# A change to a kernel

A Trainium2 kernel in raw Bass. Each change is traced through the code before it is run; then its result is given, and at the end why.

## The inputs

From the reference program:

~~~python
D_MODEL = 1024
BATCH = 1
SEQ = 256
DEPTH = 2
N_MIXERS = 2
D_FF = 4 * D_MODEL
NORM_EPS = 1e-6
GLA_HEADS = 4
GLA_DK = D_MODEL // 2 // GLA_HEADS
GLA_DV = D_MODEL // GLA_HEADS
GLA_GATE_RANK = 16
GLA_TAU = 16.0
GLA_CHUNK = 64
GLA_IN = 2 * GLA_HEADS * GLA_DK + 2 * D_MODEL + GLA_GATE_RANK
DIFF_HEADS = 8
DIFF_DH = D_MODEL // DIFF_HEADS // 2
DIFF_DV = 2 * DIFF_DH
DIFF_IN = 3 * D_MODEL
ROPE_THETA = 500000.0
ROPE_DIM = DIFF_DH // 4
Q_BLOCK = 128
N_GLA = (DEPTH + 1) // 2
N_DIFF = DEPTH // 2
EPS = 1e-6
BLOCK = 128
RET_HEADS = D_MODEL // 256
RET_DK = 256
RET_DV = 2 * RET_DK
RET_QK = RET_HEADS * RET_DK
RET_V = RET_HEADS * RET_DV
RET_IN = 2 * RET_QK + 2 * RET_V
ROPE_BASE = 10000.0
SB_HEADS = D_MODEL // 64
SB_DH = 64
SB_IN = 3 * SB_HEADS * SB_DH
D_FF_2 = 2816
CONV_W = 3
_drawn_inputs = setup_inputs
def setup_inputs(seed=0):
    out = dict(first_inputs(seed))
    for name, value in second_inputs(seed + 1).items():
        if name != "x":
            out[name + "_2"] = value
    return out
def setup_inputs(seed=0):
    import zlib
    import numpy as np
    out = dict(_drawn_inputs(seed))
    spreads = {}
    factors = {'gla_b_a': 3.28,
     'gla_b_r': 8.0,
     'gla_norm_g': 3.488,
     'diff_subln_g': 3.161,
     'sb_norm_2': 5.107,
     'ffn_norm_2': 3.095,
     'ffn_conv_b_2': 3.135,
     'final_norm_2': 2.82}
    for name, (base, spread) in spreads.items():
        noise = np.random.default_rng([zlib.crc32(name.encode()), seed]).standard_normal(out[name].shape)
        drawn = base * np.exp(spread * noise) if base else spread * noise
        out[name] = __import__('jax').numpy.asarray(drawn.astype(out[name].dtype))
    for name, factor in factors.items():
        out[name] = (out[name] * factor).astype(out[name].dtype)
    return out
~~~

## The kernel

This version passes the check below. Parts that the changes do not touch are left out, as marked.

~~~python
import math
import numpy as np
import concourse.bass as bass
from concourse import mybir
from contextlib import ExitStack
P = 128
T = 256
TT = T // P
D = 1024
KT = D // P
DEPTH = 2
F_MLP = 4 * D
EPS = 1e-6
GH_, GDK, GDV, GCH = 4, 128, 256, 64
GRANK, GTAU = 16, 16.0
DH_, DDH, DDV = 8, 64, 128
ROPE_DIM, ROPE_THETA = 16, 500000.0
# ... lines 18 to 22 left out
NSLOT = 4
CHUNK = 2048
LAMBDA_INIT = 0.8 - 0.6 * math.exp(-0.3)
NEG = -2.0 ** 100
# ... lines 27 to 47 left out
ADA_RING = 4
# ... lines 49 to 60 left out
S_CAUS = S_SCAN + T
# ... lines 62 to 64 left out
S_INVF = S_NO + P
S_ONE = S_INVF + ROPE_DIM // 2
S_HALF = S_ONE + 1
NSHP = S_HALF + 8
NRETC = 2 * T + RH_ * 3 * P
class Count:
    def __init__(self, sem):
        self.sem, self.n = sem, 0
    def inc(self, instruction):
# ... lines 74 to 76 left out
def build(nc, x_d, pos_d, stream_d, ada_d, cols_d, shp_d, retc_d, wa_d, wa2_d, br_d, gng_d, lam_d, sub_d,
# ... lines 78 to 83 left out
    with ctx:
        def sb(name, shape, dt=f32):
            return ctx.enter_context(nc.sbuf_tensor(name, shape, dt))
        def sem(name):
            return ctx.enter_context(nc.semaphore(name))
        raw = sb("raw", [P, NSLOT, CHUNK])
        w_hi = sb("w_hi", [P, NSLOT, CHUNK], f32r)
        w_lo = sb("w_lo", [P, NSLOT, CHUNK], f32r)
        x = sb("x", [P, TT, D])
        h_hi = sb("h_hi", [P, KT, T], f32r)
        h_lo = sb("h_lo", [P, KT, T], f32r)
        row = sb("row", [P, D])
        acc = sb("acc", [P, D])
        ada_offset = nc.sbuf_base
        ada = sb("ada", [P, ADA_RING, D])
        cols = sb("cols", [P, NCOL])
        shp = sb("shp", [P, NSHP])
        mod = sb("mod", [P, ADA_PARTS * KT])
        gsc = sb("gsc", [P, 4 * KT])
        csil = sb("csil", [P, KT])
# ... lines 104 to 116 left out
        def at(name, word, shape, dt=f32):
            return nc.alloc_sbuf_tensor_at(name, [P, *shape], dt, offset=A0 + 4 * word)
        xn = at("xn", 0, [TT, D])
        h32 = at("h32", 2048, [KT, T])
        nd = at("nd", 4096, [TT, P])
        sq_out = at("sq_out", 4352, [TT, D])
        g_eb = at("g_eb", 0, [GH_, T])
        g_en = at("g_en", 1024, [GH_, T])
        g_es = at("g_es", 2048, [GH_, T])
        g_q = at("g_q", 3072, [GH_, TT, 2, P])
        g_ki = at("g_ki", 5120, [GH_, T])
        g_ks = at("g_ks", 6144, [GH_, T])
        g_w2 = at("g_w2", 6144, [GH_ * GDK])
        g_a = at("g_a", 6656, [T])
# ... lines 131 to 136 stand in the diff
        g_t = at("g_t", 10240, [GH_, T])
        g_b = at("g_b", 11264, [GH_, T])
        g_kst = at("g_kst", 11264, [GH_, TT, P])
        g_sm = at("g_sm", 0, [GH_, TT, P])
        g_st = at("g_st", 1024, [2, 3, GDV])
        g_o = at("g_o", 5120, [TT, D])
        m_r = at("m_r", 4096, [2, 512])
        m_sq = at("m_sq", 5120, [2, 512])
# ... lines 145 to 149 left out
        d_q = at("d_q", 0, [TT, D])
        d_k = at("d_k", 2048, [TT, D])
        d_v = at("d_v", 4096, [TT, D])
# ... lines 153 to 159 left out
        d_o = at("d_o", 10240, [TT, D])
# ... lines 161 to 176 left out
        s_k = at("s_k", 2048, [KT, T])
        s_v = at("s_v", 4096, [TT, D])
        s_b = at("s_b", 6144, [3, 2, 2, 3 * P])
        ps = ctx.enter_context(nc.psum_tensor("ps", [P, 8, 512], f32))
        ident = shp[:, S_ID:S_ID + P]
        raw_in = [sem(f"raw_in{i}") for i in range(NSLOT)]
        hi_done = [sem(f"hi_done{i}") for i in range(NSLOT)]
        lo_done = [sem(f"lo_done{i}") for i in range(NSLOT)]
# ... lines 185 to 191 stand in the diff
        shp_in = sem("shp_in")
        x_in = sem("x_in")
        small_in = sem("small_in")
        retc_in = sem("retc_in")
        fg_in = sem("fg_in")
        fn_in = sem("fn_in")
        out_in = sem("out_in")
        csil_done = sem("csil_done")
# ... lines 200 to 268 left out
        mask_done = sem("mask_done")
# ... lines 270 to 302 left out
        def slot_visit(c):
            return c if isinstance(c, tuple) else (c % NSLOT, c // NSLOT)
# ... lines 305 to 307 left out
        def ffn_chunk(c0, g, part):
            if part == 2:
                return c0 + 3 * GROUPS - 1 if g == GROUPS - 1 else ffn_chunk(c0, g + 1, 1) + 1
            return c0 + (part if g == 0 else 3 * g - 1 + part)
        def d_bank(h):
            return (2, 4, 6)[h % 3]
        def s_bank(p):
            return (2, 4, 6)[p % 3]
        def bcast(ap, n):
            k = ap.shape[1]
            return ap.rearrange("p (o k) -> p o k", o=1).to_broadcast([P, n, k])
        @block.sync
        def _(sp):
            sp.dma_start(cols[:, :], cols_d).then_inc(cols_in, 16)
# ... lines 322 to 330 stand in the diff
                for s in range(NSLOT):
                    sp.wait_ge(lo_done[s], i)
                    sp.dma_start(raw[:, s, :], stream_d[bass.ds((i * NSLOT + s) * P, P), :]).then_inc(raw_in[s], 16)
            for c in range(NCHUNK - NCHUNK % NSLOT, NCHUNK):
                s, v = slot_visit(c)
                sp.wait_ge(lo_done[s], v)
                sp.dma_start(raw[:, s, :], stream_d[c * P:(c + 1) * P, :]).then_inc(raw_in[s], 16)
            for t in range(TT):
                sp.wait_ge(fin_done, 1 + t)
                sp.dma_start(out_d[t * P:(t + 1) * P, :], xn[:, t, :]).then_inc(out_in, 16)
            sp.wait_ge(out_in, 16 * TT)
        @block.gpsimd
        def _(pool):
# ... lines 344 to 347 left out
            def inverse_rms(out, sums, n, width):
                pc.inc(pool.tensor_scalar(sums, sums, 1.0 / width, EPS, ALU.mult, ALU.add))
                pool.wait_ge(pool_chain, pc.n)
                return pool.tensor_tensor(out, sums, shp[:, S_HALF:S_HALF + n], ALU.pow)
            def norm(k):
                pool.wait_ge(mean_done, k + 1)
                pool.tensor_tensor(rstd[:, 0:TT], ssq[:, 4:6], shp[:, S_HALF:S_HALF + TT], ALU.pow)\
                    .then_inc(rstd_done, 1)
            def ada_load(s):
                pool.wait_ge(ada_step, s - ADA_RING + 1)
# ... lines 358 to 363 stand in the diff
            pool.memset(g_q[:, :, :, :, :], 0.0).then_inc(qzero, 1)
            for s in range(2 * KT + ADA_RING, 5 * KT):
                ada_load(s)
            for h in range(GH_):
                pool.wait_ge(gsq_done, 2 * h + 2)
                inverse_rms(stat[:, 1, 2 * h:2 * h + 2], stat[:, 0, 2 * h:2 * h + 2], 2, GDV).then_inc(grs_done, 1)
            norm(1)
            with pool.Fori(0, MLP_BODIES) as i:
                for k in range(KT):
                    pool.wait_ge(ada_step, i * KT + (5 * KT + k - ADA_RING + 1))
                    pool.dma_start(ada[:, k % ADA_RING, :], ada_d[bass.ds((i * KT + (5 * KT + k)) * P, P), :])\
                        .then_inc(ada_more[k % ADA_RING], 16)
            norm(2)
            for s in range(8 * KT, 11 * KT + ADA_RING):
# ... lines 378 to 381 left out
            for s in range(11 * KT + ADA_RING, ADA_STEPS):
                ada_load(s)
            norm(3)
            pool.wait_ge(ada_step, ADA_STEPS)
            pool.dma_start(retc[:, :], retc_d).then_inc(retc_in, 16)
            pool.wait_ge(ada_mm, ADA_PARTS)
            pool.dma_start(acc[:, :], fg_d).then_inc(fg_in, 16)
            norm(4)
            norm(5)
            pool.dma_start(acc[:, :], fn_d).then_inc(fn_in, 16)
# ... lines 392 to 394 left out
            for k in range(6, 10):
                norm(k)
        @block.scalar
        def _(act):
            ac = Count(act_chain)
            def hi(c):
                if not isinstance(c, tuple) and c >= NCHUNK:
                    return
                s, v = slot_visit(c)
                act.wait_ge(raw_in[s], v * 16 + 16)
                if isinstance(c, tuple) or v:
                    act.wait_ge(used[s], v)
                act.activation(w_hi[:, s, :], raw[:, s, :], ACT.Copy).then_inc(hi_done[s], 1)
            def squares(k, x_count, dst=sq_out):
                for n in range(4):
                    t, half = n // 2, n % 2
# ... lines 411 to 414 left out
                    part = slice(half * 512, (half + 1) * 512)
                    act.activation(dst[:, t, part], x[:, t, part], ACT.Square, scale=D ** -0.5,
                                   accum_out=ssq[:, 2 * half + t:2 * half + t + 1]).then_inc(ssq_done, 1)
            def norm(k, x_count, stage, late, scale_col, bias_col):
                squares(k, x_count)
                hi(late)
                norm_rows(stage, scale_col, bias_col)
# ... lines 422 to 429 left out
            def split_stage(stage, dst):
                for b in range(4):
                    act.wait_ge(tr_done, 4 * stage + b + 1)
                    act.activation(dst[:, 2 * b:2 * b + 2, :].rearrange("p k t -> p (k t)"), ps[:, 4 + b, :],
                                   ACT.Copy).then_inc(hh_done, 1)
            def read_y(y, dst, scale=1.0, func=ACT.Copy):
# ... lines 436 to 439 left out
            def gate_row(g):
                act.wait_ge(gate_mm, g + 1)
                for j in range(2):
                    last = act.activation(row[:, j * 512:(j + 1) * 512], ps[:, 6 + j, :], ACT.Copy, scale=-1.0)
                last.then_inc(gate_done, 1)
            act.wait_ge(cols_in, 16)
            act.activation(csil[:, :], cols[:, COL_C:COL_C + KT], ACT.Silu).then_inc(csil_done, 1)
            act.wait_ge(x_in, 16)
            squares(0, None, xn)
# ... lines 449 to 463 stand in the diff
            act.activation(g_t[:, :, :], g_t[:, :, :], ACT.Ln, bias=shp[:, S_ONE:S_ONE + 1]).then_inc(ln_done, 1)
            hi(C_GV + 4)
            hi(C_GV + 5)
            act.wait_ge(rel_done, 1)
            act.activation(g_eb[:, :, :], g_b[:, :, :], ACT.Exp, scale=1.0 / GTAU)
            act.activation(g_en[:, :, :], g_b[:, :, :], ACT.Exp, scale=-1.0 / GTAU)
            act.activation(el[:, :], g_b[:, :, :].rearrange("p h (c j) -> p (h c) j", j=GCH)[:, :, GCH - 1],
                           ACT.Exp, scale=1.0 / GTAU)
            act.activation(g_es[:, :, :], g_t[:, :, :], ACT.Exp, scale=1.0 / GTAU).then_inc(eb_done, 1)
            hi(C_GV + 6)
            read_y(Y_GV, g_v)
            for c in range(C_GV + 3, C_GR + 2):
                hi(c + 4)
            for b in range(2):
                act.wait_ge(kt_mm, b + 1)
                act.activation(g_kst[:, 2 * b:2 * b + 2, :, :].rearrange("p h t k -> p (h t k)"), ps[:, 6 + b, :],
                               ACT.Copy).then_inc(kst_done, 1)
            for c in range(C_GR + 2, C_GO):
                hi(c + 4)
# ... lines 483 to 493 left out
            for c in range(C_GO, C_GO + 3):
                hi(c + 4)
            gate_row(0)
            act.wait_ge(gsc_done, 2)
            norm(1, X_GLA, TR_N1, C_GO + 7, lambda kt: gsc[:, KT + kt:KT + kt + 1],
                 lambda kt: mod[:, SH_C * KT + kt:SH_C * KT + kt + 1])
            def mlp(layer, c0):
# ... lines 501 to 510 left out
                hi(c0 + 4)
                unit(B + 1, 1, False, c0 + 1)
                hi(c0 + 5)
                hi(c0 + 6)
                with act.Fori(0, MLP_BODIES) as it:
                    for j in range(MLP_UNROLL):
                        c = c0 + 3 + 2 * j
                        unit(it * MLP_UNROLL + (B + 2 + j), j % 2, True, (c % NSLOT, it * 2 + c // NSLOT))
                        for c in (c + 4, c + 5):
                            hi((c % NSLOT, it * 2 + c // NSLOT))
                c = c0 + 7 + 2 * MLP_UNROLL * MLP_BODIES
                for i in range(2 + MLP_UNROLL * MLP_BODIES, UNITS):
                    unit(B + i, i % 2, True, c - 4)
                    hi(c)
                    hi(c + 1)
# ... lines 526 to 529 left out
            norm(2, X_M0, TR_N2, C_DQ + 3, lambda kt: gsc[:, 2 * KT + kt:2 * KT + kt + 1],
                 lambda kt: mod[:, (6 + SH_T) * KT + kt:(6 + SH_T) * KT + kt + 1])
            def d_features(dst, n):
                for b in range(4):
                    act.wait_ge(dtr, n + b + 1)
                    act.activation(dst[:, 2 * b:2 * b + 2, :].rearrange("p k t -> p (k t)"), ps[:, 4 + b, :],
                                   ACT.Copy).then_inc(dtr_act, 1)
            for c in range(C_DQ, C_DQ + 3):
                hi(c + 4)
            read_y(Y_DQ, d_q, DDH ** -0.5)
            for c in range(C_DQ + 3, C_DK + 3):
                hi(c + 4)
            read_y(Y_DK, d_k)
            hi(C_DK + 7)
            d_features(d_qt, 0)
            hi(C_DV + 4)
            hi(C_DV + 5)
            d_features(d_kt, 4)
            hi(C_DV + 6)
            read_y(Y_DV, d_v)
            hi(C_DV + 7)
            def d_exp(h):
                act.wait_ge(ds_max, h + 1)
                r = h % 3
                for i in range(2):
                    for t, first, n in ((1, 0, 2 * P), (0, 2 * P, P)):
                        k = 2 * i + t
                        last = act.activation(d_p[:, r, i, first:first + n], ps[:, d_bank(h) + i, first:first + n],
                                              ACT.Exp, bias=d_st[:, r, 0, k:k + 1], accum_out=d_st[:, r, 1, k:k + 1])
                last.then_inc(ds_exp, 1)
            def d_out(h):
# ... lines 561 to 565 left out
                act.activation(d_o[:, :, h * DDV:(h + 1) * DDV], out, ACT.Copy).then_inc(do_act, 1)
# ... lines 567 to 574 left out
            for c in range(C_DO, C_DO + 3):
                hi(c + 4)
            gate_row(2)
            act.wait_ge(gsc_done, 4)
            norm(3, X_DIFF, TR_N3, C_DO + 7, lambda kt: gsc[:, 3 * KT + kt:3 * KT + kt + 1],
# ... lines 580 to 582 left out
            norm(5, X_FG, TR_N4, C_RQ + 3, lambda kt: cols[:, COL_RET + kt:COL_RET + kt + 1], None)
            for c in range(C_RQ, C_RV + 3):
                hi(c + 4)
            read_y(Y_RV0, r_v[:, :, 0:D])
            for c in range(C_RV + 3, C_RV + 7):
                hi(c + 4)
            read_y(Y_RV1, r_v[:, :, D:2 * D])
            for c in range(C_RV + 7, C_RG + 3):
                hi(c + 4)
            read_y(Y_RG0, r_g[:, :, 0:D], 1.0, ACT.Silu)
            for c in range(C_RG + 3, C_RG + 7):
                hi(c + 4)
            read_y(Y_RG1, r_g[:, :, D:2 * D], 1.0, ACT.Silu)
            hi(C_RG + 11)
# ... lines 597 to 602 left out
            for c in range(C_RO, C_RO + 7):
                hi(c + 4)
            norm(6, X_RET, TR_N5, C_RO + 11, lambda kt: cols[:, COL_FFN + kt:COL_FFN + kt + 1], None)
            def ffn(layer, c0):
# ... lines 607 to 618 left out
                for g in range(GROUPS):
                    last_tap(g, 0)
                    hi(c)
# ... lines 622 to 624 left out
                    hi(c + 1)
                    c += 2
                    if g:
                        hi(c)
                        c += 1
            ffn(0, C_F0)
            norm(7, X_F0, TR_N6, C_SQ + 3, lambda kt: cols[:, COL_SB + kt:COL_SB + kt + 1], None)
            for n in range(2 * KT // 2):
                act.wait_ge(*multiplied(C_SQ + n))
                dst, m = (s_q, n) if n < 4 else (s_k, n - 4)
                act.activation(dst[:, 2 * m:2 * m + 2, :].rearrange("p k t -> p (k t)"), ps[:, 4 + n % 4, :], ACT.Copy,
                               scale=SDH ** -0.5 if n < 4 else 1.0).then_inc(c_act, 1)
                hi(C_SQ + n + 4)
            for c in range(C_SV, C_SV + 3):
# ... lines 639 to 644 stand in the diff
                if p >= 3:
                    act.wait_ge(so_mm, p - 2)
                ac.inc(act.activation(ln, ps[:, s_bank(p):s_bank(p) + 2, 0:3 * P], ACT.Abs))
                act.wait_ge(act_chain, ac.n)
                ac.inc(act.activation(ln, ln, ACT.Exp, scale=-1.0))
                act.wait_ge(act_chain, ac.n)
                act.activation(ln, ln, ACT.Ln, bias=shp[:, S_ONE:S_ONE + 1]).then_inc(sln, 1)
            def s_exp(p):
# ... lines 653 to 655 left out
            def s_out(p):
                act.wait_ge(so_mm, p + 1)
                act.activation(h_hi[:, p, :], ps[:, so_bank(p), 0:T], ACT.Copy).then_inc(so_hi, 1)
# ... lines 659 to 667 left out
            for c in range(C_SO, C_SO + 3):
                hi(c + 4)
            norm(8, X_SB, TR_N7, C_SO + 7, lambda kt: cols[:, COL_FFN + KT + kt:COL_FFN + KT + kt + 1], None)
# ... lines 671 to 673 left out
        def _(dve):
            dc = Count(dve_chain)
            def link(instruction):
                dc.inc(instruction)
                dve.wait_ge(dve_chain, dc.n)
            def lo(c):
                if not isinstance(c, tuple) and c >= NCHUNK:
                    return
                s, v = slot_visit(c)
# ... lines 683 to 704 stand in the diff
                                  cols[:, COL_ADAB + p * KT:COL_ADAB + (p + 1) * KT], ALU.add).then_inc(mod_done, 1)
            def norm_scale(n, p):
                dve.wait_ge(mod_done, p + 1)
                dve.scalar_tensor_tensor(gsc[:, n * KT:(n + 1) * KT], mod[:, p * KT:(p + 1) * KT], 1.0,
                                         cols[:, COL_NORM + n * KT:COL_NORM + (n + 1) * KT], ALU.add, ALU.mult)\
                    .then_inc(gsc_done, 1)
                dve.wait_ge(gsc_done, n + 1)
            def norm_mean(k):
# ... lines 713 to 720 stand in the diff
                last.then_inc(nd_done, 1)
            def norm_split(stage):
                for b in range(4):
                    pair = slice(2 * b, 2 * b + 2)
                    dve.wait_ge(hh_done, 4 * stage + b + 1)
                    link(dve.tensor_copy(h_hi[:, pair, :], h32[:, pair, :]))
                    dve.tensor_tensor(h_lo[:, pair, :], h32[:, pair, :], h_hi[:, pair, :].bitcast(f32), ALU.subtract)\
# ... lines 728 to 738 left out
                last.then_inc(diag_done, 1)
            def add_gated(y, g):
                dve.wait_ge(gate_done, g + 1)
                for b in range(4):
                    dve.wait_ge(*y_written(y, b))
                    half = slice((b % 2) * 512, (b % 2 + 1) * 512)
                    dve.tensor_tensor(xn[:, b // 2, half], ps[:, b, :], row[:, half], ALU.mult).then_inc(y_dve, 1)
# ... lines 746 to 751 stand in the diff
            link(dve.tensor_copy(pf, posi[:, :]))
            for t in range(TT):
                last = dve.tensor_scalar(ang[:, 0, t, :], shp[:, S_INVF:S_INVF + 8], stat[:, 0, t:t + 1], None, ALU.mult)
            link(last)
            for n, quarter in ((2, 0.25), (3, 0.0)):
                link(dve.tensor_scalar(ang[:, 1, :, :], ang[:, 0, :, :], 1.0 / (2 * math.pi), quarter, ALU.mult, ALU.add))
                link(dve.tensor_scalar(ang[:, 1, :, :], ang[:, 1, :, :], ROUND, -ROUND, ALU.add, ALU.add))
                link(dve.scalar_tensor_tensor(ang[:, n, :, :], ang[:, 1, :, :], -TURN[0], ang[:, 0, :, :], ALU.mult, ALU.add))
                link(dve.scalar_tensor_tensor(ang[:, n, :, :], ang[:, 1, :, :], -TURN[1], ang[:, n, :, :], ALU.mult, ALU.add))
                link(dve.scalar_tensor_tensor(ang[:, n, :, :], ang[:, 1, :, :], -TURN[2], ang[:, n, :, :], ALU.mult, ALU.add))
                if quarter:
                    link(dve.tensor_scalar(ang[:, n, :, :], ang[:, n, :, :], math.pi / 2, None, ALU.add))
            dve.tensor_scalar(ang[:, 2:4, :, :].rearrange("p a t k -> p (a t k)"),
                              ang[:, 2:4, :, :].rearrange("p a t k -> p (a t k)"), PI32, -PI32, ALU.min, ALU.max)\
                .then_inc(ang_done, 1)
            lv = lamv[:, :].rearrange("p (a b k) -> p a b k", a=2, b=2)
            link(dve.tensor_tensor(lamp[:, :, :], lv[:, :, 0, :], lv[:, :, 1, :], ALU.mult))
            dve.tensor_reduce(lamc[:, 0:2], lamp[:, :, :], AX, ALU.add).then_inc(lam_sum, 1)
            dve.tensor_scalar(sub[:, :], sub[:, :], 1.0 - LAMBDA_INIT, None, ALU.mult)
            dve.wait_ge(lam_exp, 1)
            link(dve.tensor_tensor(lamc[:, 0:1], lamc[:, 3:4], lamc[:, 2:3], ALU.subtract))
# ... lines 773 to 784 stand in the diff
                lo(c)
            dve.wait_ge(a_mm, 1)
            dve.tensor_copy(g_a[0:GRANK, :], ps[0:GRANK, 4, 0:T]).then_inc(a_done, 1)
            dve.wait_ge(z_mm, 1)
            for h in range(GH_):
                last = dve.tensor_scalar(g_z[:, h, :], ps[:, 6 + h // 2, (h % 2) * T:(h % 2 + 1) * T],
                                         cols[:, COL_BA + h:COL_BA + h + 1], None, ALU.add)
            last.then_inc(z_done, 1)
# ... lines 793 to 799 left out
            link(dve.scalar_tensor_tensor(g_t[:, :, :], g_t[:, :, :], -1.0, g_z[:, :, :], ALU.mult, ALU.add))
            for h in range(GH_):
                last = dve.tensor_tensor_scan(g_b[:, h, :], shp[:, S_SCAN:S_SCAN + T], g_t[:, h, :], 0.0,
                                              ALU.mult, ALU.add)
# ... lines 804 to 809 left out
            steps(2 * KT, 4)
            lo(6)
            lo(7)
            steps(2 * KT + 4, 4)
            dve.wait_ge(eb_done, 1)
            dve.wait_ge(qzero, 1)
            for n in range(2):
# ... lines 817 to 826 left out
                steps(3 * KT + 2 * n, 2)
                if n == 0:
                    finish_part(2, 6)
            for n in range(2):
# ... lines 831 to 835 left out
                steps(3 * KT + 4 + 2 * n, 2)
            lo(C_GR + 4)
            finish_part(3, 6)
            steps(4 * KT, 2)
            lo(C_GR + 5)
            for b in range(2):
                dve.wait_ge(sc_mm, b + 1)
                dve.tensor_tensor(g_sm[:, 2 * b:2 * b + 2, :, :].rearrange("p h t k -> p (h t) k"),
                                  ps[:, 4 + b, :].rearrange("p (a k) -> p a k", a=4),
                                  bcast(shp[:, S_GLAM:S_GLAM + P], 4), ALU.mult).then_inc(sm_done, 1)
            def state(h):
# ... lines 847 to 852 left out
                link(dve.scalar_tensor_tensor(st[:, 1, :], st[:, 0, :], el[:, 4 * h + 1:4 * h + 2], kv[1],
                                              ALU.mult, ALU.add))
                dve.scalar_tensor_tensor(st[:, 2, :], st[:, 1, :], el[:, 4 * h + 2:4 * h + 3], kv[2],
                                         ALU.mult, ALU.add).then_inc(st_done, 1)
            steps(4 * KT + 2, 3)
# ... lines 858 to 860 left out
            steps(4 * KT + 5, 3)
            lo(C_GR + 7)
            for b in range(4):
                dve.wait_ge(*y_written(Y_GR, b))
                half = slice((b % 2) * 512, (b % 2 + 1) * 512)
                dve.tensor_tensor(g_r[:, b // 2, half], ps[:, b, :], row[:, half], ALU.add).then_inc(y_dve, 1)
# ... lines 867 to 883 left out
            finish_part(4, 4)
# ... lines 885 to 888 left out
            norm_diag(1)
            norm_split(TR_N1)
            lo(C_GO + 7)
            def mlp(layer, c0, with_ada):
# ... lines 893 to 905 left out
                if layer == 1:
                    finish_part(11, 6)
                lo(c0 + 6)
                with dve.Fori(0, MLP_BODIES) as it:
                    for j in range(MLP_UNROLL):
                        unit(it * MLP_UNROLL + (B + 2 + j), j % 2)
                        for q in range(2):
                            c = c0 + 7 + 2 * j + q
                            lo((c % NSLOT, it * 2 + c // NSLOT))
                            if with_ada and j < 2:
# ... lines 916 to 922 stand in the diff
                        dve.tensor_tensor(mod[:, bass.ds(it * KT + 5 * KT, KT)], ps[:, 6, 0:KT],
                                          cols[:, bass.ds(it * KT + (COL_ADAB + 5 * KT), KT)], ALU.add)\
                            .then_inc(mod_done, 1)
                c = c0 + 7 + 2 * MLP_UNROLL * MLP_BODIES
                make_diag(6 * layer + GA_C)
                for i in range(2 + MLP_UNROLL * MLP_BODIES, UNITS):
                    unit(B + i, i % 2)
                    lo(c)
# ... lines 931 to 935 left out
            norm_diag(2)
            norm_split(TR_N2)
            lo(C_DQ + 3)
            def rotate(q, done):
# ... lines 940 to 954 left out
                each(ALU.add, a2, r[2], r[3]).then_inc(done, 1)
                dve.wait_ge(done, 1)
            for e in range(3):
                lo(C_DQ + e + 4)
                steps(8 * KT + 2 * e, 2)
            lo(C_DQ + 7)
            steps(8 * KT + 6, 2)
# ... lines 962 to 964 left out
            for e in range(4):
                lo(C_DK + e + 4)
                if e == 0:
                    finish_part(8, 4)
                steps(9 * KT + 2 * e, 2)
            dve.wait_ge(*(y_read(Y_DK, 3)))
            rotate(d_k, rope_k)
            for e in range(4):
                lo(C_DV + e + 4)
                if e == 0:
                    finish_part(9, 4)
                steps(10 * KT + 2 * e, 2)
# ... lines 977 to 982 left out
            def d_combine(h):
# ... lines 984 to 994 left out
                for t, a, n in parts:
                    last = dve.scalar_tensor_tensor(d_a[:, par, a:a + n], d_p[:, r, 1, a:a + n],
                                                    d_st[:, r, 2, 2 + t:3 + t], d_a[:, par, a:a + n],
                                                    ALU.mult, ALU.add)
# ... lines 999 to 1027 left out
            finish_part(10, 4)
            norm_scale(3, 6 + SC_C)
            steps(11 * KT, 3)
            for e in range(1, 3):
                lo(C_DO + e + 4)
                steps(11 * KT + 3 * e, 3 if e == 1 else 2)
            add_gated(Y_DOUT, 2)
            norm_diag(3)
# ... lines 1036 to 1039 left out
            norm_mean(4)
            dve.wait_ge(rstd_done, 5)
            dve.wait_ge(fg_in, 16)
            for t in range(TT):
                dve.scalar_tensor_tensor(x[:, t, :], x[:, t, :], rstd[:, t:t + 1], acc[:, :], ALU.mult, ALU.mult)\
                    .then_inc(x_done, 1)
            norm_diag(5)
# ... lines 1047 to 1049 left out
            for n in range(2 * RH_):
# ... lines 1051 to 1057 left out
                dve.tensor_tensor(dst[:, 2 * h + 1, :], r_t[:, 1, 0, :], r_t[:, 0, 1, :], ALU.add)\
# ... lines 1059 to 1080 left out
            def add_plain(y):
                for b in range(4):
                    dve.wait_ge(*y_written(y, b))
                    half = slice((b % 2) * 512, (b % 2 + 1) * 512)
                    dve.tensor_tensor(x[:, b // 2, half], x[:, b // 2, half], ps[:, b, :], ALU.add).then_inc(x_done, 1)
            add_plain(Y_ROUT)
            norm_diag(6)
            norm_split(TR_N5)
            lo(C_RO + 11)
            def ffn(layer, c0):
                def earlier_taps(g, value):
                    G = GROUPS * layer + g
                    dve.wait_ge(cv_act if value else cg_act, G + 1)
                    for back in (1, 2):
                        for f in range(2):
# ... lines 1096 to 1098 left out
                            last = dve.scalar_tensor_tensor(v, src, cols[:, k:k + 1], v, ALU.mult, ALU.add)
# ... lines 1100 to 1122 left out
            norm_diag(7)
# ... lines 1124 to 1127 left out
            def s_soft(p):
# ... lines 1129 to 1131 left out
                dve.scalar_tensor_tensor(s_b[:, p % 3, 1, :, :], ps[:, s_bank(p):s_bank(p) + 2, 0:3 * P], 0.0,
                                         s_b[:, p % 3, 0, :, :], ALU.max, ALU.add).then_inc(spm, 1)
# ... lines 1134 to 1147 left out
            norm_diag(8)
# ... lines 1149 to 1152 left out
            norm_mean(9)
            dve.wait_ge(rstd_done, 10)
            dve.wait_ge(fn_in, 16)
            for t in range(TT):
                dve.scalar_tensor_tensor(xn[:, t, :], x[:, t, :], rstd[:, t:t + 1], acc[:, :], ALU.mult, ALU.mult)\
                    .then_inc(fin_done, 1)
        @block.tensor
        def _(pe):
# ... lines 1161 to 1165 left out
            def rows(c, lhs_hi, lhs_lo, start, stop, bank_free=None):
                s = chunk_ready(c)
                def step(k, t, n, p):
                    first = start and k == 0 and p == 0
                    if first and bank_free:
                        pe.wait_ge(*bank_free(2 * t + n))
                    lhs = (lhs_hi, lhs_hi, lhs_lo)[p](k, t)
                    w = (w_hi, w_lo, w_hi)[p][:, s, k * D + n * 512:k * D + (n + 1) * 512]
                    return pe.matmul(ps[:, 2 * t + n, :], lhs, w, start=first, stop=stop and k == 1 and p == 2)
# ... lines 1175 to 1189 left out
            def h_rows(c, i, n, bank_free=None, hb=h_hi, lb=h_lo, fresh=None):
# ... lines 1191 to 1193 left out
                rows(c, lambda k, t: hb[:, kt + k, t * P:(t + 1) * P], lambda k, t: lb[:, kt + k, t * P:(t + 1) * P],
                     i == 0, i == n - 1, bank_free)
            def cols_chunk(c, bank, fresh=None):
                s = chunk_ready(c)
                for f in range(2):
                    out = ps[:, bank, f * T:(f + 1) * T]
                    for kt in range(KT):
                        if fresh is not None and f == 0 and kt % 2 == 0:
                            pe.wait_ge(hl_done, 4 * fresh + kt // 2 + 1)
                        first = kt * T + f * P
                        wh, wl = w_hi[:, s, first:first + P], w_lo[:, s, first:first + P]
# ... lines 1205 to 1218 left out
                    last.then_inc(tr_done, 1)
            def norm(n):
                pe.wait_ge(nd_done, n + 1)
                for b in range(4):
                    for j in range(2):
                        for t in range(TT):
                            kt = 2 * b + j
                            last = pe.matmul(ps[:, 4 + b, j * T + t * P:j * T + (t + 1) * P],
# ... lines 1227 to 1233 stand in the diff
                    last = pe.matmul(ps[:, bank, j:j + 1], acc[:, j * P:(j + 1) * P], shp[:, S_ONE:S_ONE + 1],
                                     start=True, stop=True)
                last.then_inc(ada_mm, 1)
            def gate(g):
                pe.wait_ge(diag_done, g + 1)
                for j in range(2):
                    last = pe.matmul(ps[:, 6 + j, :], shp[:, S_NO:S_NO + P],
# ... lines 1241 to 1250 stand in the diff
                out = ps[0:GRANK, 4, 0:T]
                if kt % 2 == 0:
                    pe.wait_ge(hl_done, 4 * TR_N0 + kt // 2 + 1)
                pe.matmul(out, wa(g_wah, kt), h_hi[:, kt, :], start=kt == 0, stop=False)
                pe.matmul(out, wa(g_wah, kt), h_lo[:, kt, :], start=False, stop=False)
                last = pe.matmul(out, wa(g_wal, kt), h_hi[:, kt, :], start=False, stop=kt == KT - 1)
            last.then_inc(a_mm, 1)
# ... lines 1258 to 1265 left out
            for n in range(2):
                cols_chunk(C_GQ + n, 4 + n)
                if n == 0:
                    pe.wait_ge(z_done, 1)
                    sum_part(2, 6)
# ... lines 1271 to 1274 left out
            sum_part(3, 6)
# ... lines 1276 to 1293 left out
            def chunk_states(h):
# ... lines 1295 to 1301 left out
                for c, out in enumerate((ps[:, b, 0:GDV], ps[:, b + 1, 0:GDV], ps[:, b, GDV:2 * GDV])):
                    part = slice((c % 2) * GCH, (c % 2 + 1) * GCH)
                    last = pe.matmul(out, g_kst[part, h, c // 2, :], g_v[part, c // 2, h * GDV:(h + 1) * GDV],
# ... lines 1305 to 1325 left out
            sum_part(4, 4)
# ... lines 1327 to 1331 left out
            norm(1)
            def mlp(layer, c0, with_ada, stage):
# ... lines 1334 to 1338 left out
                def down(u, par, c, start, stop):
                    pe.wait_ge(hid_done, u + 1)
                    rows(c, lambda k, t: hid_hi[:, par, k, t * P:(t + 1) * P],
# ... lines 1342 to 1344 left out
                if layer == 1:
                    sum_part(11, 6)
                down(B, 0, c0 + 2, True, False)
                with pe.Fori(0, MLP_BODIES) as it:
                    for j in range(MLP_UNROLL):
                        u = it * MLP_UNROLL + (B + 2 + j)
                        c = c0 + 3 + 2 * j
                        up(u, j % 2, (c % NSLOT, it * 2 + c // NSLOT), True)
                        if with_ada and j == MLP_UNROLL - 1:
                            pe.wait_ge(ada_step, it * KT + 6 * KT)
                            pe.wait_ge(mod_done, it + 5)
                            for k in range(KT):
                                last = pe.matmul(ps[:, 6, k:k + 1], acc[:, k * P:(k + 1) * P],
                                                 shp[:, S_ONE:S_ONE + 1], start=True, stop=True)
                            last.then_inc(ada_mm, 1)
                        down(u + (-1), (j + 1) % 2, ((c + 1) % NSLOT, it * 2 + (c + 1) // NSLOT), False, False)
# ... lines 1361 to 1369 left out
            norm(2)
# ... lines 1371 to 1382 left out
            for i in range(4):
                h_rows(C_DK + i, i, 4, lambda b: y_read(Y_DQ, b))
                if i == 0:
                    sum_part(8, 4)
# ... lines 1387 to 1391 left out
            sum_part(9, 4)
# ... lines 1393 to 1398 left out
            def d_scores(h):
                if h >= 3:
                    pe.wait_ge(ds_exp, h - 2)
                for i in range(2):
                    f, b = slice(i * DDH, (i + 1) * DDH), d_bank(h) + i
                    pe.matmul(ps[:, b, 0:T], d_qt[f, h, P:T], d_kt[f, h, :], start=True, stop=True)
                    pe.matmul(ps[:, b, T:T + P], d_qt[f, h, 0:P], d_kt[f, h, 0:P], start=False, stop=True,
                              skip_group_check=True)
# ... lines 1407 to 1412 stand in the diff
                d_scores(h)
            for h in range(DH_):
                par = h % 2
                pe.wait_ge(da_done, h + 1)
                if h:
                    pe.wait_ge(dat_done, h)
                for j in range(3):
                    last = pe.transpose(ps[:, 1, j * P:(j + 1) * P], d_a[:, par, j * P:(j + 1) * P], ident)
# ... lines 1421 to 1433 left out
            sum_part(10, 4)
# ... lines 1435 to 1439 left out
            norm(3)
            mlp(1, C_M1, False, TR_N3)
            norm(4)
# ... lines 1443 to 1451 left out
            for h in range(RH_):
                for first, keys, queries in ((0, slice(0, P), slice(0, T)), (T, slice(P, T), slice(P, T))):
                    n = queries.stop - queries.start
                    for kk in range(2):
                        last = pe.matmul(ps[:, 4 + h, first:first + n], r_k[:, 2 * h + kk, keys],
# ... lines 1457 to 1477 left out
            transposes(TR_RA, r_g[:, :, 0:D], lambda b: (ry, 2 * (b // 2) + 2))
            transposes(TR_RB, r_g[:, :, D:2 * D], lambda b: (ry, 2 * (b // 2) + 6))
# ... lines 1480 to 1483 left out
            norm(5)
            def ffn(layer, c0, stage):
# ... lines 1486 to 1490 left out
                def down(g):
                    pe.wait_ge(hid_done, 2 * UNITS + B + g + 1)
                    rows(ffn_chunk(c0, g, 2), lambda k, t: hid_hi[:, g % 2, k, t * P:(t + 1) * P],
# ... lines 1494 to 1501 left out
            norm(6)
# ... lines 1503 to 1508 left out
            def s_scores(p):
                if p >= 3:
                    pe.wait_ge(sexp, p - 2)
                for i in range(2):
                    f, b = slice(i * SDH, (i + 1) * SDH), s_bank(p) + i
# ... lines 1514 to 1516 left out
                    for first in (0, T):
                        last = pe.matmul(ps[:, b, first:first + P], maskr[:, 0:P], maskr[:, 3 * P:4 * P],
                                         start=False, stop=True, skip_group_check=True)
                last.then_inc(z_ready, 1)
            def s_weights(p):
                pe.wait_ge(spm, p + 1)
                for i in range(2):
                    sums, b = s_b[:, p % 3, 1, i, :], s_bank(p) + i
                    pe.matmul(ps[:, b, 0:3 * P], shp[:, S_NU:S_NU + P], sums, start=False, stop=True,
                              skip_group_check=True)
                    last = pe.matmul(ps[:, b, P:2 * P], shp[:, S_NO:S_NO + P], sums[:, 2 * P:3 * P], start=False,
                                     stop=True, skip_group_check=True)
                last.then_inc(e_mm, 1)
            def s_output(p):
# ... lines 1531 to 1533 left out
                for i in range(2):
                    f, h = slice(i * SDH, (i + 1) * SDH), 2 * p + i
# ... lines 1536 to 1555 left out
            norm(7)
            ffn(1, C_F1, TR_N7)
def shape_constants():
    shp = np.zeros((P, NSHP), np.float32)
    r, c = np.arange(P)[:, None], np.arange(P)[None, :]
    shp[:, S_ID:S_ID + P] = r == c
    shp[:, S_GLAM:S_GLAM + P] = (r <= c) & (r // GCH == c // GCH)
    shp[:, S_SCAN:S_SCAN + T] = np.arange(T) % GCH != 0
    shp[:, S_CAUS:S_CAUS + 2 * P] = np.tile(np.where(c <= r, 0.0, NEG), 2)
    shp[:, S_SBM:S_SBM + P] = np.where(r < c, 0.0, NEG)
    shp[:, S_NU:S_NU + P] = np.where(r >= c, -1.0, 0.0)
    shp[:, S_NO:S_NO + P] = -1.0
    shp[:, S_INVF:S_INVF + 8] = np.float32(ROPE_THETA) ** (-np.arange(0, ROPE_DIM, 2, dtype=np.float32) / ROPE_DIM)
    shp[:, S_ONE] = 1.0
    shp[:, S_HALF:S_HALF + 8] = -0.5
# ... lines 1571 to 1582 left out
    return shp, retc
def stream(inputs):
    def cols(w, first, n):
        w = w[:, first:first + n].reshape(KT, P, n // 256, 256)
        return list(w.transpose(2, 1, 0, 3).reshape(n // 256, P, CHUNK))
    def rows(w, first=0, n=D):
        w = w[:, first:first + n]
# ... lines 1590 to 1594 left out
    out += rows(g, 2 * hk) + cols(g, 0, hk) + cols(g, hk, hk) + rows(g, 2 * hk + D) + rows(inputs["gla_w_o"][0])
    def mlp(layer):
        up, down = cols(inputs["mlp_w1"][layer], 0, F_MLP), rows(inputs["mlp_w2"][layer])
# ... lines 1598 to 1603 left out
    out += rows(d, 0) + rows(d, D) + rows(d, 2 * D) + rows(inputs["diff_w_o"][0])
# ... lines 1605 to 1608 left out
    for n in range(4):
        out += rows(r, 2 * qk + n * D)
    out += rows(inputs["ret_w_out_2"][0])
    def ffn(layer):
        w = inputs["ffn_w_up_2"][layer]
        gate, value, down = cols(w, 0, F_FFN), cols(w, F_FFN, F_FFN), rows(inputs["ffn_w_down_2"][layer])
# ... lines 1615 to 1620 left out
    out += cols(s, 0, D) + cols(s, D, D) + rows(s, 2 * D) + rows(inputs["sb_w_out_2"][0])
# ... lines 1622 to 1624 left out
def kernel(**inputs):
# ... lines 1626 to 1635 left out
    ada_w = a["ada_w"].reshape(DEPTH, D, 6, D).transpose(0, 2, 1, 3).reshape(ADA_PARTS * D, D)
    shp, retc = shape_constants()
    w_in = a["gla_w_in"][0]
    arrays = {
        "x": a["x"].reshape(TT, P, D).transpose(1, 0, 2),
# ... lines 1641 to 1644 left out
        "shp": shp,
# ... lines 1646 to 1658 left out
    out = nc.dram_tensor("out", (T, D), mybir.dt.float32, kind="ExternalOutput").ap()
    build(nc, *args, out)
    r = run(nc, [arrays], core_ids=[0])
    return r.results[0]["out"].reshape(1, T, D)
~~~

## The check

Each version is built for the chip and then run in the instruction-level simulator with its race detector on. The run must end, and the outputs must be finite and agree with the reference within bounds. A version can fail by a data race, a semaphore race, a deadlock, NaN or inf, wrong values, a read of memory that it has not written, or a refusal by the build. The simulator fills memory that was never written with NaN and refuses most reads of bytes that still belong to an earlier tile.

## Change 1, to the kernel above

~~~diff
--- before.py
+++ after.py
@@ -131,6 +131,7 @@
         g_wa = at("g_wa", 5120, [KT * GRANK])
         g_wah = at("g_wah", 5248, [KT * GRANK], f32r)
         g_wal = at("g_wal", 5376, [KT * GRANK], f32r)
+        srow = at("srow", 5504, [D])
         g_v = at("g_v", 7168, [TT, D])
         g_r = at("g_r", 9216, [TT, D])
         g_z = at("g_z", 9216, [GH_, T])
@@ -185,7 +186,10 @@
         used = [sem(f"used{i}") for i in range(NSLOT)]
         ada_in = [sem(f"ada_in{i}") for i in range(ADA_RING)]
         ada_more = [sem(f"ada_more{i}") for i in range(ADA_RING)]
+        ada_half = sem("ada_half")
         ada_step = sem("ada_step")
+        ada_pe = sem("ada_pe")
+        srow_done = sem("srow_done")
         ada_mm = sem("ada_mm")
         mod_done = sem("mod_done")
         cols_in = sem("cols_in")
@@ -322,9 +326,14 @@
             sp.dma_start(x[:, :, :], x_d).then_inc(x_in, 16)
             sp.dma_start(shp[:, :], shp_d).then_inc(shp_in, 16)
             for s in range(2 * KT):
+                part, k = s % 2, s // 2
                 if s >= ADA_RING:
-                    sp.wait_ge(ada_step, s - ADA_RING + 1)
-                sp.dma_start(ada[:, s % ADA_RING, :], ada_d[s * P:(s + 1) * P, :]).then_inc(ada_in[s % ADA_RING], 16)
+                    if part:
+                        sp.wait_ge(ada_pe, k - 1)
+                    else:
+                        sp.wait_ge(ada_step, s - ADA_RING + 2)
+                first = (part * KT + k) * P
+                sp.dma_start(ada[:, s % ADA_RING, :], ada_d[first:first + P, :]).then_inc(ada_in[s % ADA_RING], 16)
             for c in range(NSLOT):
                 sp.dma_start(raw[:, c, :], stream_d[c * P:(c + 1) * P, :]).then_inc(raw_in[c], 16)
             with sp.Fori(1, NCHUNK // NSLOT) as i:
@@ -358,6 +367,7 @@
                 pool.dma_start(ada[:, s % ADA_RING, :], ada_d[s * P:(s + 1) * P, :]).then_inc(ada_more[s % ADA_RING], 16)
             pool.wait_ge(shp_in, 16)
             norm(0)
+            pool.wait_ge(ada_pe, KT)
             for s in range(2 * KT, 2 * KT + ADA_RING):
                 ada_load(s)
             pool.wait_ge(hl_done, 4)
@@ -449,15 +459,20 @@
             act.wait_ge(ang_done, 1)
             act.activation(rope[:, :, :, :].rearrange("p a t k -> p (a t k)"),
                            ang[:, 2:4, :, :].rearrange("p a t k -> p (a t k)"), ACT.Sin).then_inc(rope_done, 1)
+            act.preload_act_table_set("natural_log_exp_and_others")
             act.activation(maskr[:, 0:P], ident, ACT.Copy)
             act.activation(maskr[:, P:4 * P], shp[:, S_CAUS:S_CAUS + 3 * P], ACT.Copy).then_inc(mask_done, 1)
             act.wait_ge(lam_sum, 1)
             act.activation(lamc[:, 2:4], lamc[:, 0:2], ACT.Exp).then_inc(lam_exp, 1)
             act.activation(g_wah[:, :], g_wa[:, :], ACT.Copy).then_inc(wah_done, 1)
-            for c in range(NSLOT):
-                hi(c)
+            act.wait_ge(ada_pe, KT)
+            for j in range(2):
+                act.activation(srow[0:1, j * 512:(j + 1) * 512], ps[0:1, 2 + j, :], ACT.Copy).then_inc(srow_done, 1)
+            hi(0)
             act.wait_ge(gsc_done, 1)
             norm_rows(TR_N0, lambda kt: gsc[:, kt:kt + 1], lambda kt: mod[:, SH_T * KT + kt:SH_T * KT + kt + 1])
+            for c in range(1, NSLOT):
+                hi(c)
             act.wait_ge(abs_done, 1)
             ac.inc(act.activation(g_t[:, :, :], g_t[:, :, :], ACT.Exp, scale=-1.0))
             act.wait_ge(act_chain, ac.n)
@@ -639,6 +654,7 @@
                 hi(c + 4)
             read_y(Y_SV, s_v)
             hi(C_SV + 7)
+            act.preload_act_table_set("natural_log_exp_and_others")
             def s_log(p):
                 act.wait_ge(z_ready, p + 1)
                 ln = s_b[:, p % 3, 0, :, :]
@@ -683,22 +699,21 @@
                 dve.wait_ge(hi_done[s], v + 1)
                 dve.tensor_tensor(w_lo[:, s, :], raw[:, s, :], w_hi[:, s, :].bitcast(f32), ALU.subtract)\
                     .then_inc(lo_done[s], 1)
-            def add_step(s, k, ring_fill, early=False):
-                dve.wait_ge((ada_in if early else ada_more)[k % ADA_RING], ring_fill)
-                rows, ck = ada[:, k % ADA_RING, :], csil[:, k:k + 1]
-                if k == 0:
-                    dve.tensor_scalar(acc[:, :], rows, ck, None, ALU.mult).then_inc(ada_step, 1)
-                else:
-                    dve.wait_ge(ada_step, s)
-                    dve.scalar_tensor_tensor(acc[:, :], rows, ck, acc[:, :], ALU.mult, ALU.add).then_inc(ada_step, 1)
+            def add_step(s, k, slot, landed, ring_fill, inc=1):
+                dve.wait_ge(landed[slot], ring_fill)
+                for half, done in ((slice(0, 512), ada_half), (slice(512, D), ada_step)):
+                    rows, ck = ada[:, slot, half], csil[:, k:k + 1]
+                    if k == 0:
+                        dve.tensor_scalar(acc[:, half], rows, ck, None, ALU.mult).then_inc(done, inc)
+                    else:
+                        dve.wait_ge(done, s)
+                        dve.scalar_tensor_tensor(acc[:, half], rows, ck, acc[:, half], ALU.mult, ALU.add)\
+                            .then_inc(done, inc)
             def steps(first, n):
                 for s in range(first, first + n):
-                    if s % KT == 0 and s:
+                    if s % KT == 0:
                         dve.wait_ge(ada_mm, s // KT)
-                    if s < 2 * KT:
-                        add_step(s, s % KT, 16 * (s // ADA_RING + 1), True)
-                    else:
-                        add_step(s, s % KT, 16 * ((s - 2 * KT) // ADA_RING + 1))
+                    add_step(s, s % KT, s % ADA_RING, ada_more, 16 * ((s - 2 * KT) // ADA_RING + 1))
             def finish_part(p, bank):
                 dve.wait_ge(ada_mm, p + 1)
                 dve.tensor_tensor(mod[:, p * KT:(p + 1) * KT], ps[:, bank, 0:KT],
@@ -713,8 +728,9 @@
                 dve.wait_ge(ssq_done, 4 * (k + 1))
                 dve.scalar_tensor_tensor(ssq[:, 4:6], ssq[:, 0:2], EPS, ssq[:, 2:4], ALU.add, ALU.add)\
                     .then_inc(mean_done, 1)
-            def norm_diag(k):
-                norm_mean(k)
+            def norm_diag(k, mean=True):
+                if mean:
+                    norm_mean(k)
                 dve.wait_ge(rstd_done, k + 1)
                 for t in range(TT):
                     last = dve.tensor_scalar(nd[:, t, :], ident, rstd[:, t:t + 1], None, ALU.mult)
@@ -746,6 +762,16 @@
                     dve.wait_ge(*y_read(y, b))
                     dve.tensor_tensor(x[:, b // 2, half], x[:, b // 2, half], xn[:, b // 2, half], ALU.add)\
                         .then_inc(x_done, 1)
+            def early_step(k):
+                add_step(2 * k, k, 2 * k % ADA_RING, ada_in, 16 * (2 * k // ADA_RING + 1), 2)
+            dve.wait_ge(csil_done, 1)
+            early_step(0)
+            norm_mean(0)
+            early_step(1)
+            norm_diag(0, False)
+            early_step(2)
+            early_step(3)
+            early_step(4)
             dve.wait_ge(small_in, 16 * 7)
             dve.wait_ge(shp_in, 16)
             pf = stat[:, 0, 0:TT]
@@ -773,12 +799,10 @@
             link(dve.tensor_scalar(lamc[:, 0:1], lamc[:, 0:1], -LAMBDA_INIT, None, ALU.add))
             dve.wait_ge(wah_done, 1)
             dve.tensor_tensor(g_wal[:, :], g_wa[:, :], g_wah[:, :].bitcast(f32), ALU.subtract).then_inc(wal_done, 1)
-            norm_diag(0)
-            dve.wait_ge(csil_done, 1)
-            steps(0, KT)
+            for k in range(5, KT):
+                early_step(k)
             finish_part(0, 0)
-            steps(KT, KT)
-            finish_part(1, 0)
+            finish_part(1, 1)
             norm_scale(0, SC_T)
             norm_split(TR_N0)
             for c in range(NSLOT):
@@ -916,7 +940,7 @@
                                 for k in (4 * j + 2 * q, 4 * j + 2 * q + 1):
                                     if k == 0:
                                         dve.wait_ge(ada_mm, it + 5)
-                                    add_step(it * KT + (5 * KT + k), k,
+                                    add_step(it * KT + (5 * KT + k), k, k % ADA_RING, ada_more,
                                              it * 32 + 16 * ((3 * KT + k) // ADA_RING + 1))
                     if with_ada:
                         dve.wait_ge(ada_mm, it + 6)
@@ -1227,7 +1251,7 @@
                                              x[:, t, kt * P:(kt + 1) * P], nd[:, t, :], start=True, stop=True)
                     last.then_inc(tr_done, 1)
             def sum_part(p, bank):
-                pe.wait_ge(ada_step, (p + 1) * KT)
+                pe.wait_ge(ada_step, max(p + 1, 2) * KT)
                 if p:
                     pe.wait_ge(mod_done, p)
                 for j in range(KT):
@@ -1241,10 +1265,22 @@
                                      diag[:, 4 * j:4 * j + 4, :].rearrange("p k n -> p (k n)"), start=True, stop=True)
                 last.then_inc(gate_mm, 1)
             pe.wait_ge(shp_in, 16)
-            pe.wait_ge(mask_done, 1)
-            norm(0)
+            pe.wait_ge(csil_done, 1)
+            for k in range(KT):
+                slot = (2 * k + 1) % ADA_RING
+                pe.wait_ge(ada_in[slot], 16 * ((2 * k + 1) // ADA_RING + 1))
+                for j in range(2):
+                    last = pe.matmul(ps[0:1, 2 + j, :], csil[:, k:k + 1], ada[:, slot, j * 512:(j + 1) * 512],
+                                     start=k == 0, stop=k == KT - 1)
+                last.then_inc(ada_pe, 1)
+                if k == 1:
+                    norm(0)
             sum_part(0, 0)
-            sum_part(1, 0)
+            for j in range(KT):
+                pe.wait_ge(srow_done, j // 4 + 1)
+                last = pe.matmul(ps[:, 1, j:j + 1], srow[0:1, j * P:(j + 1) * P], shp[0:1, S_ONE:S_ONE + 1],
+                                 start=True, stop=True)
+            last.then_inc(ada_mm, 1)
             pe.wait_ge(wal_done, 1)
             wa = lambda w, kt: w[:, kt * GRANK:(kt + 1) * GRANK]
             for kt in range(KT):
@@ -1407,6 +1443,7 @@
                     last = pe.matmul(ps[:, b, P:3 * P], maskr[:, 0:P], maskr[:, P:3 * P], start=False, stop=True,
                                      skip_group_check=True)
                 last.then_inc(ds_mm, 1)
+            pe.wait_ge(mask_done, 1)
             pe.wait_ge(dtr_act, 8)
             pe.wait_ge(*y_read(Y_DV, 3))
             for h in range(3):
~~~

### Trace

1. Hunks in order.
 - `srow` at word 5504, shape `[D]`.
 - New semaphores `ada_half`, `ada_pe`, `srow_done`.
 - SP interleaves parts 0 (even s) and 1 (odd s) of the ada stream over four slots.
 - Pool waits `ada_pe` KT before s = 16.
 - ScalarE gains two table preloads, copies banks 2 and 3 to `srow`, and moves `hi(1..3)` later.
 - `add_step` splits `acc` into halves; `steps` loses its early branch.
 - `norm_diag` may skip the mean; `early_step` runs first on VectorE.
 - The old `norm_diag(0)` and `steps(0, KT)` go; `finish_part(1, 1)` uses bank 1.
 - The mlp call gets new arguments.
 - TensorE: `sum_part` threshold, matmuls into banks 2 and 3, `norm(0)` after k = 1, bank 1 from `srow`, `mask_done` moved to the diff layer.

2. SP ring. For s = 4 (slot 0, last used by k = 0 of part 0) the wait is `ada_step` ≥ 2. `early_step(0)` increments by 2, so it holds exactly after k = 0. For s = 14 the wait is 12, met by `early_step(5)`, whose slot is 10 % 4 = 2, the same as 14 % 4. For s = 5 the wait is `ada_pe` ≥ 1, the matmul that read slot 1 at k = 0; s = 15 waits for 6, k = 5 in slot 3. Each slot is released by its own reader.

3. Landing counts. `early_step(k)` waits `16 * (2k // 4 + 1)`: k = 0 gives 16 on slot 0, k = 7 gives 64 on slot 2. TensorE at k = 7 waits 16 * (15 // 4 + 1) = 64 on slot 3. Four loads per slot make 64, and each load follows a release that followed the previous landing, so increments of two loads do not mix.

4. Does the accumulation chain hold? `early_step(k)` passes s = 2k and both halves wait for 2k; both counters go 2, 4, ..., 16. `steps(16, ...)` starts at k = 0, writes without a chain wait, then waits for 17 at s = 17. Before s = 16 it waits `ada_mm` ≥ 2, which comes after `sum_part(0, 0)` has read `acc`. `sum_part(0)` waits 16 through `max(p + 1, 2)`, and `sum_part(2)` waits 24. Closed.

5. Pool: s = 16 waits `ada_step` 13, which with steps of two means 14: k = 6, slot 0 read. s = 17 and 19 reuse slots read by TensorE; `pool.wait_ge(ada_pe, KT)` covers them. s = 18 needs 15, so 16, k = 7 in slot 2. All released.

6. Is `ident` read before `shp` lands? `norm_diag(0, False)` precedes VectorE's own `shp_in` wait. Its `rstd_done` wait is met by Pool's `norm(0)`, which follows `pool.wait_ge(shp_in, 16)`. The order is transitive. `x` read by TensorE in `norm(0)` is ordered through `nd_done`, `ssq_done` and `x_in`.

7. Deadlock? TensorE stops after k = 1 for `nd_done` 1. VectorE reaches `norm_diag(0)` after `early_step(0)` and `early_step(1)`, which need only s = 0 and s = 2, and these wait for nothing. `early_step(4)` needs s = 8, behind s = 7 on SP, which needs `ada_pe` 2; k = 1's increment is issued before `norm(0)`. VectorE then supplies `lam_sum`, ScalarE gives `wah_done`, `early_step(5..7)` finish. No cycle among the printed lines.

8. PSUM. The row accumulates in banks 2 and 3, with `start` only at k = 0, one group per bank. `norm(0)` writes banks 4 to 7 in between, so by the Trainium skill's PSUM page its zero regions are other banks. ScalarE reads banks 2 and 3 after `ada_pe` 8, while TensorE goes on in banks 0 and 1. VectorE reads bank 0 after `ada_mm` 1 while TensorE writes bank 1. No bank is shared.

9. Operands. The row matmul has K = 128, M = 1, N = 512; the transposing one has K = 1, M = 128, N = 1. Both fit one bank and start at partition 0. `maskr` moves its wait to before the first `d_scores`; the later `s_scores` is behind it on TensorE. For the preload's effect, the Trainium skill does not say.

10. Who else owns the bytes of `srow`? It covers words 5504 to 6527. `g_wal` ends at 5376 + 128 = 5504, so that edge is clean. `g_w2 = at("g_w2", 6144, [GH_ * GDK])` covers 6144 to 6655. The overlap is words 6144 to 6527: `srow` columns 640 to 1023 lie on `g_w2` columns 0 to 383. ScalarE writes only partition 0, which is row 0 of the 16 gate rows.

11. Is `g_w2` live at that time? Its load is in left-out lines, but the small inputs in the signature are pos, wa, wa2, br, gng, lam and sub: seven, matching `dve.wait_ge(small_in, 16 * 7)`. VectorE passes that wait before `lam_sum`, and ScalarE waits `lam_sum` before copying `srow`. So the weights have landed and the copy then overwrites them. Their consumer must come after `a_done`, since the second gate product multiplies `g_w2` with `g_a`, and `g_a` is copied only after `a_mm`, issued after the `srow` matmuls. No printed line refills `g_w2`.

12. Does a detector see it first? The DMA is ordered before the copy through `small_in` and `lam_sum`; the copy is ordered before the TensorE reads through `srow_done`. So the overwrite is ordered and the bytes are finite: no race and no NaN. Row 0 of the gate weight becomes modulation sums for heads 0, 1 and most of 2 (384 = 3 * 128 columns, thus all of heads 0 to 2). `z`, the log decay, its scan and the exponentials then carry wrong gates into GLA.

13. The ring, chain and bank changes close. The overlap of `srow` with `g_w2` is met on every schedule, given that the weight is among the seven small loads. The forecast is finite outputs that disagree; the uncertainty is the hidden load line and how strongly the gate row moves the result.

Verdict before the run: it gives wrong values (chance of passing: 8 in 100).

### Result

The version read memory that it had not written, or went out of bounds.

~~~text
RuntimeError: Attempt to read data for sbuf tensor g_w2_59 (id: 41) accessed memory that's potentially conflicting with
  - srow_64 (line 118, 
~~~

## Trying a fix

Steps 10 and 11 name it. The message's refused reader is g_w2_59 (id 41), and srow_64 is the conflicting owner; line 118 is likely the shared allocation in at, and the text is cut there. Word 0 suits srow: squares(0, None, xn) already scratches 0 to 2047.

~~~diff
--- before.py
+++ after.py
@@ -132,5 +132,5 @@
         g_wah = at("g_wah", 5248, [KT * GRANK], f32r)
         g_wal = at("g_wal", 5376, [KT * GRANK], f32r)
-        srow = at("srow", 5504, [D])
+        srow = at("srow", 0, [D])
         g_v = at("g_v", 7168, [TT, D])
         g_r = at("g_r", 9216, [TT, D])
~~~

Words 0 to 1023 hold only scratch squares then. Those writes precede the srow copy through ssq_done, rstd_done, nd_done and ada_pe; the next writer, g_eb, waits rel_done, likely behind z_mm, after TensorE has read srow. No space is added and g_w2 stays intact. A second fault later in the new ring, banks or accumulation halves, hidden by the early stop, remains the main risk. Chance of passing: 85 in 100.

The patched version passed the check.

The run confirms that `srow` at word 0 clears the refusal and that the patched version passes this check; it was not run on a chip. The patch cures the fault by separating live bytes. It adds no wait and gives up no part of the change: `srow` overlaps `xn` scratch, dead by then, and `g_eb`, written later. That `rel_done` follows `z_mm` was marked likely and rests on left-out lines. The order does not hang on it: `act.wait_ge(gsc_done, 1)` stands before the write of `g_eb` on ScalarE, and VectorE raises `gsc_done` only after `finish_part(1, 1)` has waited for the matmuls that read `srow`. The other hunks ran only together, so none is proven alone.

## Why change 1 failed

The check states the deciding rule: the simulator refuses most reads of bytes that still belong to an earlier tile. For the read of `g_w2` that tile is `srow`, written on the same words before the read. An order between the two writes does not lift it, because a read under the old name still finds bytes last written under the new one.

Here the second ScalarE copy, j = 1, takes the words, and no printed line fills `g_w2` again before its use. The reading instruction is not named; likely it is the second gate product on TensorE.

Before the change no printed line wrote words 6144 to 6655 between the likely load and that read; `g_ks`, which starts at the same word, is likely written later.

On a chip the two addresses coincide as well, so with the weight loaded before the copy, row 0 of the gate weight would be overwritten and the values wrong; not run.

The trace in hindsight. Steps 10 and 11 found the overlap with correct numbers. Step 12 stopped short at: "So the overwrite is ordered and the bytes are finite: no race and no NaN." That sentence holds for the two kinds of failure it names, but the check lists a third, the refused read, and the step goes on to wrong gates as if the read took place. It comes before any output can be compared, so step 13's "finite outputs that disagree" and the verdict of wrong values are false; the low chance of passing was right. This followed from the printed `at` lines and the check's text.

Step 12's "most of 2" is also a slip: 384 columns are the whole of heads 0 to 2, as its own bracket says. Step 11's count of seven small inputs is an inference from a partly printed signature, though its conclusion that the load came first agrees with the message. The patched version changed only the offset of `srow` and passed, so no second fault showed in this check. Step 9's last sentence is false: the Trainium skill's page "ScalarE: Activation LUTs" tells that a table load makes a set of functions active, and that `natural_log_exp_and_others` holds both exp and ln.

To carry over. To carry over: when a new buffer is placed at a fixed word offset over a shared area, compare its whole range with every live neighbour; after an ordered overwrite, most reads of the bytes under the old name, with no new write under that name in between, are refused by this simulator at that read, before values are compared.
